# A change to a kernel

A Trainium2 kernel in raw Bass. Each change is traced through the code before it is run; then its result is given, and at the end why.

## The inputs

From the reference program:

~~~python
D_MODEL = 1024
BATCH = 1
SEQ = 256
DEPTH = 2
DEC_BATCH = 1
DEC_SEQ = 2048
PAST_LEN = 256
GRID_W = 64
HEAD_DIM = 64
N_GROUPS = 4
GROUP_W = D_MODEL // N_GROUPS
A_HEADS = GROUP_W // HEAD_DIM
A_KV = max(1, A_HEADS // 2)
B_HEADS = GROUP_W // HEAD_DIM
C_HEADS = GROUP_W // HEAD_DIM
D_HEADS = GROUP_W // HEAD_DIM
WINDOW = 128
QBLK = 128
NA_ROWS = 8
NA_COLS = 16
NA_QCOLS = 16
NA_KCOLS = 32
NCB = GRID_W // NA_QCOLS
CHUNK = 64
ROPE_BASE = 10000.0
EPS = 1e-6
NEG = -1e30
LB_FLOOR = 1e-30
IN_WIDTHS = (GROUP_W, A_KV * HEAD_DIM, A_KV * HEAD_DIM, GROUP_W,
             GROUP_W, GROUP_W, GROUP_W, GROUP_W,
             GROUP_W, GROUP_W, GROUP_W, GROUP_W,
             GROUP_W, GROUP_W, GROUP_W, GROUP_W, GROUP_W)
IN_WIDTH = sum(IN_WIDTHS)
kernel_name = 'hybrid_diffusion_parallel_heads_step'
_drawn_inputs = setup_inputs
def setup_inputs(seed: int = 0) -> dict:
    key = jax.random.key(seed)
    ks = jax.random.split(key, 20)
    nrm = jax.random.normal
    f32 = jnp.float32
    ret_init = jnp.log(2.0 ** (5.0 + jnp.arange(C_HEADS, dtype=f32)) - 1.0)
    return {
        'x_prompt': nrm(ks[0], (BATCH, SEQ, D_MODEL), f32),
        'x_sample': nrm(ks[1], (DEC_BATCH, DEC_SEQ, D_MODEL), f32),
        'c': nrm(ks[2], (DEC_BATCH, D_MODEL), f32),
        'cache_win_k': nrm(ks[3], (DEC_BATCH, DEPTH, PAST_LEN, A_KV, HEAD_DIM), f32),
        'cache_win_v': nrm(ks[4], (DEC_BATCH, DEPTH, PAST_LEN, A_KV, HEAD_DIM), f32),
        'cache_na_k': nrm(ks[5], (DEC_BATCH, DEPTH, PAST_LEN, B_HEADS, HEAD_DIM), f32),
        'cache_na_v': nrm(ks[6], (DEC_BATCH, DEPTH, PAST_LEN, B_HEADS, HEAD_DIM), f32),
        'state_ret': nrm(ks[7], (DEC_BATCH, DEPTH, 2, C_HEADS, HEAD_DIM, HEAD_DIM), f32),
        'state_hgrn': nrm(ks[8], (DEC_BATCH, DEPTH, 2, D_HEADS, HEAD_DIM, HEAD_DIM), f32),
        'c_ctx': nrm(ks[9], (D_MODEL,), f32),
        'w_ada': nrm(ks[10], (DEPTH, D_MODEL, 3 * D_MODEL), f32) * D_MODEL ** -0.5,
        'b_ada': nrm(ks[11], (DEPTH, 3 * D_MODEL), f32) * 0.02,
        'g_pre': 1.0 + 0.02 * nrm(ks[12], (DEPTH, D_MODEL), f32),
        'g_post': 1.0 + 0.02 * nrm(ks[13], (DEPTH, D_MODEL), f32),
        'w_in': nrm(ks[14], (DEPTH, D_MODEL, IN_WIDTH), f32) * D_MODEL ** -0.5,
        'w_out': nrm(ks[15], (DEPTH, D_MODEL, D_MODEL), f32) * D_MODEL ** -0.5,
        'attn_sink': nrm(ks[16], (DEPTH, A_HEADS), f32) * 0.5,
        'na_rpb': nrm(ks[17], (DEPTH, B_HEADS, 2 * NA_ROWS - 1, 2 * NA_COLS - 1), f32) * 0.1,
        'ret_decay_logit': ret_init[None, None, :] + 0.1 * nrm(ks[18], (DEPTH, 2, C_HEADS), f32),
        'hgrn_lb_logit': nrm(ks[19], (DEPTH, 2, D_HEADS * HEAD_DIM), f32) * 0.5,
    }
def setup_inputs(seed=0):
    import zlib
    import numpy as np
    out = dict(_drawn_inputs(seed))
    spreads = {}
    factors = {'state_hgrn': 8.0, 'g_post': 3.558, 'attn_sink': 8.0, 'na_rpb': 8.0}
    for name, (base, spread) in spreads.items():
        noise = np.random.default_rng([zlib.crc32(name.encode()), seed]).standard_normal(out[name].shape)
        drawn = base * np.exp(spread * noise) if base else spread * noise
        out[name] = __import__('jax').numpy.asarray(drawn.astype(out[name].dtype))
    for name, factor in factors.items():
        out[name] = (out[name] * factor).astype(out[name].dtype)
    return out
~~~

## The kernel

This version passes the check below. Parts that the changes do not touch are left out, as marked.

~~~python
from contextlib import ExitStack
import numpy as np
import concourse.bass as bass
from concourse import mybir
F32 = mybir.dt.float32
BF16 = mybir.dt.bfloat16
ALU = mybir.AluOpType
ACT = mybir.ActivationFunctionType
AX_X = mybir.AxisListType.X
P = 128
D_MODEL = 1024
KC = D_MODEL // P
DEPTH = 2
CTX, LAT, PAST = 256, 2048, 256
CT = CTX // P
NT = (CTX + LAT) // P
HD = 64
HEADS = 4
GW = HEADS * HD
# ... lines 20 to 22 left out
ROW_W = IN_W + 2 * GW
NP = NT // 2
# ... lines 25 to 33 left out
AHEAD = 2
# ... lines 35 to 40 left out
KEY_COL = (0, 8, 24, 32)
# ... lines 42 to 44 left out
BAND_W = 15 * 32
BAND_N = 3 * 16 * HEADS * BAND_W
# ... lines 47 to 50 left out
def shape_constants():
    t = np.arange(P)
    low = (t[:, None] >= 0)
    before = t[:, None] < t[None, :]
# ... lines 55 to 101 left out
    rope = np.zeros((CTX + LAT + PAST, 2, HD), np.float32)
# ... lines 103 to 113 left out
def made(n, units=0):
    return n * (units + AHEAD)
class Steps:
    def __init__(self, eng, sem, base):
        self.eng, self.sem, self.base, self.n = eng, sem, base, 0
    def mark(self, ins):
        ins.then_inc(self.sem, 1)
        self.n += 1
    def wait(self):
        self.eng.wait_ge(self.sem, self.base + self.n)
BAND_LOADS = DEPTH * (9 + 1 + 9)
class Own:
    def __init__(self, eng, sem):
        self.eng, self.sem, self.n = eng, sem, 0
    def mark(self, ins):
        ins.then_inc(self.sem, 1)
        self.n += 1
    def wait(self):
        self.eng.wait_ge(self.sem, self.n)
# ... lines 133 to 198 left out
        self.turned = self.by_act = self.by_dve = self.weighed = 0
# ... lines 200 to 202 left out
    made = {}
# ... lines 204 to 252 left out
def build(nc, ins, outs):
# ... lines 254 to 256 left out
    rows = nc.dram_tensor("projected", (NT * P, ROW_W), F32, kind="Internal").ap()
    mixed = nc.dram_tensor("mixed", (NT * P, D_MODEL), F32, kind="Internal").ap()
    gate_row = nc.dram_tensor("gate_row", (2, D_MODEL), F32, kind="Internal").ap()
    bands = nc.dram_tensor("bands", (DEPTH * BAND_N,), F32, kind="Internal").ap()
# ... lines 261 to 282 left out
    ps = arena.enter_context(nc.psum_tensor("ps", [P, 8, GRP], F32))
# ... lines 284 to 289 left out
        a.name, a.cq, a.ck, a.cv, a.cg, a.col, a.k_w = name, cq, ck, cv, cg, col, keys
# ... lines 291 to 294 left out
        a.out_t = sb(s, f"{name}_out_t", [P, 2, GW])
# ... lines 296 to 345 left out
        a.name, a.stage, a.col = name, stage, col
        a.raw = sb(s, f"{name}_raw", [P, 2, stream_w])
# ... lines 348 to 353 left out
        a.out_t = sb(s, f"{name}_out_t", [P, 2, GW])
# ... lines 355 to 359 left out
        ret = scan(s, "ret", RET, 4 * GW, 2 * GW, 2 * GW)
        ret.rope_t = sb(s, "ret_rope_t", [P, 2, 2 * HD])
        ret.rope_b = sb(s, "ret_rope_b", [P, 2, 2 * HD])
        ret.tmp = sb(s, "ret_tmp", [P, 2 * GW])
        ret.x = sb(s, "ret_x", [P, 2, 2 * GW])
        ret.xT = sb(s, "ret_xT", [P, 2, 4, P])
        ret.qd = sb(s, "ret_qd", [P, 2, 2, 2, P])
        ret.p = sb(s, "ret_p", [P, 2, 2, 2, P])
# ... lines 368 to 425 left out
    def settled(eng):
        eng.sem_inc(passed, 1)
# ... lines 428 to 433 left out
    scored, nm_ready, e_ready, weighed, out_ready = (
# ... lines 435 to 438 left out
    ret.lay, hg.lay = (lambda l: 2 * l), (lambda l: 2 * l + 1)
# ... lines 440 to 442 left out
    ret.stored = hg.stored = pair("scan_stored")
    ret.val_in = hg.val_in = pair("scan_val_in")
# ... lines 445 to 447 left out
        a.b_in, a.raw_in = pair(f"{a.name}_b_in"), pair(f"{a.name}_raw_in")
        a.tab_in, a.turned, a.p_done, a.p_ready, a.o_done, a.x_ready, a.f_step = (
            sem(f"{a.name}_{x}") for x in ("tab_in", "turned", "p_done", "p_ready", "o_done", "x_ready", "f_step"))
    ret.b_step, ret.x_step, ret.qd_ready = sem("ret_b_step"), sem("ret_x_step"), sem("ret_qd_ready")
# ... lines 452 to 462 left out
    def load_w(sp, l, g):
        src = w_in[l].rearrange("(k p) n -> p k n", p=P)
        if g >= 2:
            sp.wait_ge(proj_done, W_USED[l, g - 2])
        if g < NG - 1:
            sp.dma_start(w_sb[:, g % 2], src[:, :, g * GRP:(g + 1) * GRP]).then_inc(w_loaded[g % 2], 16)
        else:
            for at, frm in ((0, IN_W - GW), (GW, IN_W - GRP)):
                sp.dma_start(w_sb[:, 1, :, at:at + GW], src[:, :, frm:frm + GW]).then_inc(w_loaded[1], 16)
    def scores_of(hp):
        return ps[:, 2 + 2 * hp:4 + 2 * hp, :].rearrange("p a n -> p (a n)")
    TURN_BANK, OUT_BANK = 6, 7
# ... lines 475 to 478 left out
    def tok(t):
        return bass.ds(t * P, P)
# ... lines 481 to 496 left out
    def tiles(eng, pre, post):
        pre(0, 0, 0)
        pre(0, 1, 0)
        post(0, 0, 0)
        pre(1, 0, 1)
        post(0, 1, 0)
        with eng.Fori(1, NP - 1) as i:
            pre(i, 1, 1)
            post(i, 0, 1)
            pre(i + 1, 0, 1)
            post(i, 1, 1)
        pre(NP - 1, 1, 1)
        post(NP - 1, 0, 1)
        post(NP - 1, 1, 1)
# ... lines 511 to 514 left out
    def _(sp):
# ... lines 516 to 521 left out
        sp.dma_start(lb_raw[:, 0, :], lb_in[0:1, :].broadcast_to([P, 2 * GW])).then_inc(lb_loaded, 16)
        for d in range(1, DEPTH):
            sp.dma_start(lb_raw[:, d, :], lb_in[d:d + 1, :].broadcast_to([P, 2 * GW])).then_inc(lb_loaded, 16)
        for l in range(DEPTH):
# ... lines 526 to 535 left out
            for t in range(NT):
                if t >= 2:
                    sp.wait_ge(x_turned, l * NT + t - 1)
                sp.dma_start(xt[:, t % 2], x_all[tok(t), :] if l == 0 else streams[l, tok(t), :]).then_inc(x_in[t % 2], 16)
            load_w(sp, l, 2)
            gate(sp, l, PROJECT)
            for a in (win, nei):
                plan = ATT[l, a.name]
                def load_key(item):
                    k = plan.key_at[item]
                    if k >= 4:
                        if a is win:
                            sp.wait_ge(k_rot, l * SLOT_N + k - 3)
                        else:
                            sp.wait_ge(turned_in, plan.use[plan.key_use[plan.keys[k - 4]]].turned)
                    if item[0] == "r":
                        cb, g = item[1:]
                        src = grid_ap(rows, ROW_W, 4 * g, KEY_COL[cb], 4, 32, a.ck, GW)
                    elif item[0] == "p" or item[1] >= NT:
                        src = a.cache_k[l, item[1] % NT * P:(item[1] % NT + 1) * P, :]
                    else:
                        src = rows[tok(item[1]), a.ck:a.ck + a.k_w]
                    sp.dma_start(a.k_raw[:, k % 4], src).then_inc(k_in[k % 4], 16)
                    if a is win:
                        sp.dma_start(a.rope_t[:, k % 4], rope_in[tok(item[1]), :]).then_inc(k_in[k % 4], 16)
                def load_value(item):
# ... lines 562 to 570 left out
                    if item[0] == "p" or t >= NT:
                        src = a.cache_v[l, t % NT * P:(t % NT + 1) * P, :]
                    else:
                        src = rows[tok(t), a.cv:a.cv + a.k_w]
                    if a is win:
                        sp.dma_start(a.v[:, t, :], src).then_inc(k_in[k % 4], 16)
                    else:
                        sp.dma_start((a.v_past if item[0] == "p" else a.v_own)[:, t, :], src).then_inc(v_fixed, 16)
                def load_query(tau):
                    b = tau % 2
                    if tau >= 2:
                        if a is win:
                            sp.wait_ge(q_rot, l * NT + tau - 1)
                        else:
                            sp.wait_ge(turned_in, plan.use[plan.query_use[tau - 2]].turned)
                    sp.dma_start(a.q_raw[:, b], tok_rows(rows, a, tau, a.cq, GW, ROW_W)).then_inc(q_in[b], 16)
                    if a is win:
                        sp.dma_start(a.rope_q[:, b], rope_in[tok(tau), :]).then_inc(q_in[b], 16)
                def load_gate(tau):
                    if tau >= 2:
                        sp.wait_ge(out_ready, plan.tile + tau - 1)
                    sp.dma_start(a.gate_t[:, tau % 2], tok_rows(rows, a, tau, a.cg, GW, ROW_W)).then_inc(gate_in[tau % 2], 16)
                def load_bias(kind, ck):
# ... lines 594 to 597 left out
                    for r, (first, rel) in enumerate(BAND_AT[kind]):
                        src = bass.AP(tensor=bands.tensor, offset=l * BAND_N + ck * 16 * HEADS * BAND_W + rel * 32,
# ... lines 600 to 602 left out
                if a is win:
                    sp.dma_start(win_mask[:, :], cols("window")).then_inc(mask_in, 16)
                    sp.dma_start(sink[:, :], sink_in[l:l + 1, :].broadcast_to([P, HEADS])).then_inc(mask_in, 16)
# ... lines 606 to 635 left out
            for a in (ret, hg):
                if a is ret:
                    sp.dma_start(lg[:, :], decay_in[bass.ds(l, 1), :].broadcast_to([P, 2 * HEADS])).then_inc(a.tab_in, 16)
# ... lines 639 to 648 left out
                for d, state in enumerate((a.sf, a.sb)):
                    for g, src in enumerate(state_ap(st_ret if a is ret else st_hgrn, l, d)):
                        sp.dma_start(state[:, 1, g * HD:(g + 1) * HD], src).then_inc(a.s_in, 16)
                def load_back(i, b, c):
                    t = back_tile(i, b)
                    u = l * NT + 2 * i + b
                    v = a.lay(l) * NT + 2 * i + b
                    sp.wait_ge(a.bk_ready, made(1, v - 1))
                    sp.wait_ge(a.bkv_done, made(1, v - 1))
                    settled(sp)
                    if a is ret:
                        sp.dma_start(a.braw[:, b], rows[tok(t), C_CK:C_CK + 2 * GW]).then_inc(a.b_in[b], 16)
                        sp.dma_start(a.rope_b[:, b], rope_in[tok(t), :]).then_inc(a.b_in[b], 16)
                    else:
                        sp.dma_start(a.braw[:, b, 0:GW], rows[tok(t), C_LF + GW:C_LF + 2 * GW]).then_inc(a.b_in[b], 16)
                        sp.dma_start(a.braw[:, b, GW:2 * GW], rows[tok(t), C_DI:C_DI + GW]).then_inc(a.b_in[b], 16)
                        sp.dma_start(a.braw[:, b, 2 * GW:3 * GW], rows[tok(t), C_KD + GW:C_KD + 2 * GW]).then_inc(a.b_in[b], 16)
                backward(sp, load_back)
                with sp.Fori(0, NP) as i:
                    for b in range(2):
                        t = 2 * i + b
                        v = a.lay(l) * NT + t
                        sp.wait_ge(a.kf_ready, made(1, v - 1))
                        if a is ret:
                            sp.wait_ge(a.x_ready, made(1, l * NT + t - 1))
                            settled(sp)
                            sp.dma_start(a.raw[:, b, 0:2 * GW], rows[tok(t), C_CQ:C_CV]).then_inc(a.raw_in[b], 16)
                            sp.dma_start(a.rope_t[:, b], rope_in[tok(t), :]).then_inc(a.raw_in[b], 16)
                        else:
                            sp.wait_ge(a.e_done, made(8, l * NT + t - 1))
                            settled(sp)
                            sp.dma_start(a.raw[:, b, 0:3 * GW], rows[tok(t), C_DQ:C_DG]).then_inc(a.raw_in[b], 16)
                            sp.dma_start(a.raw[:, b, 5 * GW:7 * GW], rows[tok(t), C_KD:C_KD + 2 * GW]).then_inc(a.raw_in[b], 16)
                        if a is ret:
                            sp.wait_ge(a.out_ready, made(1, v - 1))
# ... lines 684 to 686 left out
                        settled(sp)
                        if a is ret:
                            sp.dma_start(a.raw[:, b, 2 * GW:4 * GW], rows[tok(t), C_CV:C_CV + 2 * GW]).then_inc(a.val_in[b], 16)
                        else:
                            sp.dma_start(a.raw[:, b, 3 * GW:5 * GW], rows[tok(t), C_DG:C_DG + 2 * GW]).then_inc(a.val_in[b], 16)
# ... lines 692 to 694 left out
            for c in range(2):
                sp.dma_start(gp_sb[:, c], gate_row[c:c + 1, :].broadcast_to([P, D_MODEL])).then_inc(wo_in, 16)
            with sp.Fori(0, NP) as i:
                for b in range(2):
                    t = 2 * i + b
                    sp.wait_ge(mx_turned, made(1, l * NT + t - 1))
                    sp.dma_start(mx_t[:, b], mixed[tok(t), :]).then_inc(mx_in[b], 16)
                    sp.wait_ge(y_ready, made(1, l * NT + t - 1))
                    sp.dma_start(xo_t[:, b], x_all[tok(t), :] if l == 0 else streams[l, tok(t), :]
                                 ).then_inc(xo_in[b], 16)
# ... lines 705 to 710 stand in the diff
        for l in range(DEPTH):
            for ck, col in enumerate((0, 16, 48)):
                at = KEY_COL[COL_KIND.index(ck)]
                first = [min(max(col + c - 8, 0), GRID_W - NA_COLS) for c in range(16)]
                runs = [(c, 1) for c in range(16)] if ck != 1 else [(0, 16)]
                if ck == 0:
                    runs = [(c, 1) for c in range(8)] + [(8, 8)]
                if ck == 2:
                    runs = [(0, 8)] + [(c, 1) for c in range(8, 16)]
                for c, n in runs:
                    rel = first[c] - (col + c) + 15
                    dst = bass.AP(tensor=bands.tensor, offset=l * BAND_N + (ck * 16 + c) * HEADS * BAND_W + first[c] - at,
                                  ap=[[HEADS * BAND_W + 1, n], [32, HEADS * 15], [1, NA_COLS]])
                    pool.dma_start(dst, rpb_in[l, :, rel:rel + NA_COLS].unsqueeze(0).broadcast_to([n, HEADS * 15, NA_COLS])
                                   ).then_inc(band_in, 16)
        for l in range(DEPTH):
# ... lines 727 to 734 left out
            def store_piece(g, t):
                p = PIECES[l, g, t]
                piece_out(pool, p)
                if g < 7:
                    pool.dma_start(rows[tok(t), g * GRP:(g + 1) * GRP], row_t[:, p.slot]).then_inc(row_stored[p.slot], 16)
                else:
                    pool.dma_start(rows[tok(t), C_DG:C_DG + GRP], row_t[:, p.slot]).then_inc(row_stored[p.slot], 16)
                if g == 6:
                    pool.dma_start(rows[tok(t), C_KD:C_KD + GRP], kd_t[:, p.bounds % 2]).then_inc(kd_stored[p.bounds % 2], 16)
            def all_stored(g, t):
                p = PIECES[l, g, t]
                for n in range(p.n - STAGING + 1, p.n + 1):
                    pool.wait_ge(row_stored[PIECES[n].slot], PIECES[n].stored)
# ... lines 748 to 754 left out
            for a in (win, nei):
# ... lines 756 to 760 left out
                def store_out(tau):
                    pool.wait_ge(out_ready, plan.tile + tau + 1)
                    pool.dma_start(tok_rows(mixed, a, tau, a.col, GW, D_MODEL), a.out_t[:, tau % 2]
                                   ).then_inc(mixed_stored[tau % 2], 16)
                for slot in range(1, 2 * NT + 1):
                    store_piece(*PROJ_ORDER[a.name][slot - 1])
                    if slot % 2 == 1 and slot >= 3:
                        store_out((slot - 3) // 2)
                store_out(NT - 1)
                all_stored(*PROJ_ORDER[a.name][-1])
                if a is win:
                    for dst, at, n in ((out_nk, C_BK, GW), (out_nv, C_BV, GW)):
                        pool.dma_start(dst[l], rows[0:CTX, at:at + n]).then_inc(kv_saved, 16)
                    pool.wait_ge(kv_saved, 64 * l + 64)
                for b in range(2):
                    pool.wait_ge(mixed_stored[b], 16 * ((plan.tile + NT) // 2))
                gate(pool, l, a.stage)
            for g, t in PROJ_ORDER["rest"]:
                store_piece(g, t)
            all_stored(*PROJ_ORDER["rest"][-1])
# ... lines 781 to 793 stand in the diff
                for d, state in enumerate((a.sf, a.sb)):
                    for g, dst in enumerate(state_ap(out_ret if a is ret else out_hgrn, l, d)):
                        pool.dma_start(dst, state[:, 0, g * HD:(g + 1) * HD]).then_inc(a.s_saved, 16)
                for b in range(2):
                    pool.wait_ge(a.stored[b], 16 * NP * (a.lay(l) + 1))
                pool.wait_ge(a.s_saved, 64 * (a.lay(l) + 1))
                settled(pool)
                gate(pool, l, a.stage)
            with pool.Fori(0, NP) as i:
                for b in range(2):
                    t = 2 * i + b
                    pool.wait_ge(y_ready, made(1, l * NT + t + 1))
                    settled(pool)
                    pool.dma_start(streams[bass.ds(l + 1, 1), tok(t), :].rearrange("a p n -> p (a n)"), y_t[:, b]
                                   ).then_inc(y_stored[b], 16)
            for b in range(2):
                pool.wait_ge(y_stored[b], 16 * (l + 1) * NP)
            settled(pool)
            gate(pool, l, OUTPUT)
    @block.tensor
    def _(pe):
        pe.wait_ge(consts_in, 48)
        pe.sem_inc(mx_turned, AHEAD)
        pe.sem_inc(y_done, AHEAD)
        for name in (ret.bkv_done, ret.kv_done):
            pe.sem_inc(name, AHEAD)
        for name in (ret.turned, ret.p_done, ret.o_done, hg.x_ready, hg.f_turned):
            pe.sem_inc(name, AHEAD)
        for name in (hg.p_done, hg.o_done):
            pe.sem_inc(name, AHEAD * HEADS)
        pe.sem_inc(hg.e_done, AHEAD * 8)
        pe.wait_ge(setup, SETUP_DVE)
        for l in range(DEPTH):
# ... lines 827 to 869 left out
            for a in (win, nei):
# ... lines 871 to 875 left out
                def prep(slot):
# ... lines 877 to 879 left out
                    for item in plan.preps[slot]:
                        if item[0] == "q":
# ... lines 882 to 886 left out
                            src, n = (a.q_rope if a is win else a.q_raw)[:, b], 2
                        else:
# ... lines 889 to 893 left out
                            src, n = (a.k_rope if a is win else a.k_raw)[:, k % 4], a.k_w // P
# ... lines 895 to 997 left out
            def back_ret(i, b, c):
# ... lines 999 to 1001 left out
                pe.wait_ge(ret.bs_ready, made(1, v - 1))
                outer(ret.kd[:, b], ret.braw[:, b, GW:2 * GW], b, b).then_inc(ret.bkv_done, 1)
            backward(pe, back_ret)
            def turn_ret(i, b, c):
                u = l * NT + 2 * i + b
                v = ret.lay(l) * NT + 2 * i + b
                pe.wait_ge(ret.x_ready, made(1, u + 1))
# ... lines 1009 to 1011 left out
                last.then_inc(ret.turned, 1)
            def products_ret(i, b, c):
# ... lines 1014 to 1016 left out
                pe.wait_ge(ret.p_ready, made(1, u))
# ... lines 1018 to 1023 left out
                pe.wait_ge(ret.kf_ready, made(1, v + 1))
                pe.wait_ge(ret.val_in[b], 16 * (ret.lay(l) * NP + i + 1))
                pe.wait_ge(ret.sf_ready, made(1, v))
                outer(ret.kd[:, b], ret.raw[:, b, 2 * GW:3 * GW], 6, b).then_inc(ret.kv_done, 1)
                pe.wait_ge(ret.p_ready, made(1, u + 1))
                pe.wait_ge(ret.qd_ready, made(1, u + 1))
# ... lines 1030 to 1078 left out
            def products_hg(i, b, c):
                u = l * NT + 2 * i + b
                v = hg.lay(l) * NT + 2 * i + b
                def weights(h):
# ... lines 1083 to 1088 left out
                    for blk in range(2):
                        at = slice(blk * 64, (blk + 1) * 64)
                        other = slice((1 - blk) * 64, (2 - blk) * 64)
# ... lines 1092 to 1129 left out
            def turn_mixed(i, b, c):
                u = l * NT + 2 * i + b
                pe.wait_ge(mx_in[b], 16 * (l * NP + i + 1))
# ... lines 1133 to 1151 left out
    def _(act):
        act.sem_inc(mT_act, AHEAD)
        act.sem_inc(yr_ready, AHEAD)
        for name in (ret.xT_ready, ret.sb_ready, ret.r_ready):
            act.sem_inc(name, AHEAD)
        act.sem_inc(hg.f_exp, AHEAD)
        act.sem_inc(hg.d_ready, AHEAD * 8)
        act.sem_inc(hg.p_ready, AHEAD * HEADS)
# ... lines 1160 to 1164 left out
        for l in range(DEPTH):
            gate(act, l, MODULATE)
            def rstd(x, b, steps, ready, junk):
                steps.mark(nc.scalar.activation(junk, x, ACT.Square, accum_out=stat[:, b, 0:1]))
                steps.wait()
                steps.mark(nc.scalar.activation(stat[:, b, 1:2], stat[:, b, 0:1], ACT.Ln, bias=eps[:, 0:1],
                                                scale=1.0 / D_MODEL))
                steps.wait()
                nc.scalar.activation(stat[:, b, 2:3], stat[:, b, 1:2], ACT.Exp, scale=-0.5).then_inc(ready, 1)
            def x_rstd(t):
                act.wait_ge(x_in[t % 2], 16 * (l * NP + t // 2 + 1))
# ... lines 1176 to 1184 left out
            def take_piece(g, t):
                p = PIECES[l, g, t]
                act.wait_ge(proj_done, p.n + 1)
                if p.n >= STAGING:
                    act.wait_ge(row_stored[p.slot], p.stored - 16)
# ... lines 1190 to 1214 left out
            for a in (win, nei):
                plan = ATT[l, a.name]
                def take_prep(slot):
                    use = plan.use["prep", slot]
                    act.wait_ge(turned_in, use.turned)
                    at = 0
                    for item in plan.preps[slot]:
# ... lines 1222 to 1231 left out
                        src = ps[:, TURN_BANK, at * P:(at + n) * P]
# ... lines 1233 to 1235 left out
                def take_turned(u, f):
                    use = plan.use["t", u, f]
                    n = len(fills_of(plan.near(u // 2) + CT)[f]) * P
                    act.wait_ge(turned_in, use.turned)
# ... lines 1240 to 1244 left out
                def exps(u):
# ... lines 1246 to 1249 left out
                    if u >= 2:
                        last_fill = len(fills_of(plan.near((u - 2) // 2) + CT)) - 1
                        act.wait_ge(turned_in, plan.use["t", u - 2, last_fill].turned)
# ... lines 1253 to 1278 left out
            def norm_stats(a, b, u, v):
# ... lines 1280 to 1282 left out
                steps.wait()
# ... lines 1284 to 1305 left out
            def take_x(i, b, c):
                u = l * NT + 2 * i + b
                v = ret.lay(l) * NT + 2 * i + b
                act.wait_ge(ret.turned, made(1, u + 1))
                act.wait_ge(ret.p_done, made(1, u - 1))
                act.wait_ge(ret.qd_ready, made(1, u - 1))
# ... lines 1312 to 1319 left out
            def decay_back(i, b, c):
                u = l * NT + 2 * i + b
                v = hg.lay(l) * NT + 2 * i + b
                act.wait_ge(hg.turned, u + 1)
                act.wait_ge(hg.bs_ready, made(1, v - 1))
                nc.scalar.activation(hg.ed[:, b], ps[:, b, 0:GW + 2], ACT.Exp).then_inc(hg.ready, 1)
            backward(act, decay_back)
            def take_hg(i, b, c):
                u = l * NT + 2 * i + b
                v = hg.lay(l) * NT + 2 * i + b
                act.wait_ge(hg.x_ready, made(1, u + 1))
# ... lines 1331 to 1345 left out
            def weights_hg(i, b, c):
                u = l * NT + 2 * i + b
                v = hg.lay(l) * NT + 2 * i + b
                for h in range(HEADS):
                    act.wait_ge(hg.tc_ready, made(HEADS, u) + h + 1)
                    act.wait_ge(hg.o_done, made(HEADS, u) + h - 1)
                    for blk in range(2):
                        at, other = slice(blk * 64, (blk + 1) * 64), slice((1 - blk) * 64, (2 - blk) * 64)
                        nc.scalar.activation(hg.p[at, h % 2, at], hg.tc[at, h % 2, :], ACT.Copy)
                        last = nc.scalar.activation(hg.p[at, h % 2, other], ps[at, 4 + h % 2, (SLOTS + 1) * 64:(SLOTS + 2) * 64],
                                                    ACT.Copy)
                    last.then_inc(hg.p_ready, 1)
                norm_stats(hg, b, u, v)
            tiles(act, take_hg, weights_hg)
            gate(act, l, HGRN)
            def turned(i, b, c):
# ... lines 1362 to 1366 left out
            def y_rstd(i, b, c):
                u = l * NT + 2 * i + b
                steps = Steps(act, yr_step, u * 2)
                act.wait_ge(y_done, made(1, u + 1))
                act.wait_ge(y_stored[b], 16 * (l * NP + i))
                rstd(ps[:, 4 + 2 * b:6 + 2 * b, :], b, steps, yr_ready,
                     y_t[:, b].rearrange("p (k n) -> p k n", n=GRP))
            tiles(act, turned, y_rstd)
            gate(act, l, OUTPUT)
    @block.vector
    def _(dve):
        dve.sem_inc(mT_dve, AHEAD)
# ... lines 1379 to 1385 stand in the diff
        dve.sem_inc(hg.gated, AHEAD)
        dve.sem_inc(hg.tc_ready, AHEAD * HEADS)
        nc.vector.memset(eps[:, :], EPS)
        nc.vector.memset(ones[:, :], 1.0)
        dve.wait_ge(consts_in, 48)
        nc.vector.memset(neg_t[:, :], NEG).then_inc(neg_ready, 1)
        dve.wait_ge(lb_loaded, 16 * DEPTH)
        steps = Steps(dve, setup, 0)
        steps.mark(nc.vector.tensor_tensor(lbd[:, 0], lb_raw[:, 0], lb_raw[:, 1], ALU.max))
        steps.wait()
# ... lines 1396 to 1399 left out
        steps.mark(nc.vector.tensor_tensor(lb_raw[:, 0], lb_raw[:, 0], lb_raw[:, 1], ALU.add))
        steps.mark(nc.vector.tensor_scalar(cond_e[:, :, :], cond_e[:, :, :], 1.0, None, ALU.add))
        steps.wait()
        steps.mark(nc.vector.reciprocal(oml[:, 0], lb_raw[:, 0]))
        steps.mark(nc.vector.reciprocal(cond_e[:, :, :], cond_e[:, :, :]))
        steps.wait()
# ... lines 1406 to 1408 left out
        steps.wait()
        steps.mark(nc.vector.tensor_scalar(lbd[:, :, :], lbd[:, :, :], LB_FLOOR, None, ALU.max))
        steps.wait()
        steps.mark(nc.vector.tensor_scalar(oml[:, :, :], lbd[:, :, :], -1.0, 1.0, ALU.mult, ALU.add))
        assert steps.n == SETUP_DVE, steps.n
        own = Own(dve, dve_step)
        for l in range(DEPTH):
            dve.wait_ge(modw_in, 48 * (l + 1))
            dve.wait_ge(wa_used, (l + 1) * KC)
            own.mark(nc.vector.tensor_tensor(
                mod[:, :, :], ps[:, 0, 0:6 * KC].rearrange("p (n c) -> p n c", c=2),
                mod_w[:, 0:3 * KC].unsqueeze(2).broadcast_to([P, 3 * KC, 2]), ALU.add))
            own.wait()
            own.mark(nc.vector.tensor_scalar(mod[:, KC:2 * KC, :], mod[:, KC:2 * KC, :], 1.0, None, ALU.add))
            own.wait()
            nc.vector.tensor_tensor(mod[:, KC:3 * KC, :], mod[:, KC:3 * KC, :],
                                    mod_w[:, 3 * KC:5 * KC].unsqueeze(2).broadcast_to([P, 2 * KC, 2]), ALU.mult
# ... lines 1426 to 1437 left out
            def take_piece(g, t):
# ... lines 1439 to 1445 left out
                own.wait()
                own.mark(nc.vector.reciprocal(e, e))
                own.wait()
# ... lines 1449 to 1452 left out
                own.wait()
                own.mark(nc.vector.tensor_tensor(f_t[:, 0, :], e, lbd[:, l, :], ALU.add))
                own.wait()
# ... lines 1456 to 1460 left out
                nc.vector.tensor_tensor(out, e, f_t[:, 1, :], ALU.add).then_inc(piece_dve, 1)
# ... lines 1462 to 1471 left out
            def rotate(src, tab, cos_t, sin_t, heads):
# ... lines 1473 to 1476 left out
                for s in range(2):
                    x = src.rearrange("p (h f s n) -> p h f s n", f=2, s=2, n=nf)[:, :, :, 1 - s, :]
                    y = sin_t.rearrange("p (h f s n) -> p h f s n", f=2, s=2, n=nf)[:, :, :, s, :]
                    sin = tab[:, HD:2 * HD].rearrange("p (f s n) -> p f s n", f=2, s=2)[:, :, s, :].unsqueeze(1)
                    own.mark(nc.vector.tensor_tensor(y, x, sin.broadcast_to([P, heads, 2, nf]), ALU.mult))
                own.wait()
            for a in (win, nei):
                plan = ATT[l, a.name]
                first_gate = plan.tile // 2
                def rotate_key(item):
# ... lines 1487 to 1491 left out
                    if k >= 4:
                        dve.wait_ge(turned_in, plan.use[plan.key_use[plan.keys[k - 4]]].turned)
                    rotate(a.k_raw[:, k % 4], a.rope_t[:, k % 4], cos_t, sin_t, 2)
                    nc.vector.tensor_tensor(a.k_rope[:, k % 4], cos_t, sin_t, ALU.add).then_inc(k_rot, 1)
                def rotate_query(tau):
# ... lines 1497 to 1500 left out
                    if tau >= 2:
                        dve.wait_ge(turned_in, plan.use[plan.query_use[tau - 2]].turned)
                    rotate(a.q_raw[:, b], a.rope_q[:, b], a.rot_cos[:, :], a.rot_sin[:, :], HEADS)
                    nc.vector.tensor_tensor(a.q_rope[:, b].rearrange("t (p k n) -> t k p n", k=2, n=HD),
                                            a.rot_cos[:, :].rearrange("t (k p n) -> t k p n", k=2, n=HD),
                                            a.rot_sin[:, :].rearrange("t (k p n) -> t k p n", k=2, n=HD), ALU.add).then_inc(q_rot, 1)
# ... lines 1507 to 1516 left out
                def maxima(u):
# ... lines 1518 to 1522 left out
                    own.wait()
                    highest = st[:, MX, pair_at]
                    if n:
# ... lines 1526 to 1537 left out
                        own.wait()
# ... lines 1539 to 1544 left out
                    if p == 1:
                        dve.wait_ge(nm_ready, plan.unit + u + 1)
                        nc.vector.tensor_tensor(st[:, SK], st[:, NM], neg_sink[:, 1], ALU.add).then_inc(sink_ready, 1)
                def take_turned(u):
                    use = plan.use["t", u, 1]
                    dve.wait_ge(turned_in, use.turned)
# ... lines 1551 to 1554 left out
                def weigh_gates(tau):
# ... lines 1556 to 1558 left out
                    if a is win:
                        own.mark(nc.vector.tensor_tensor(st[:, DN], st[:, D1], st[:, ES], ALU.add))
                        own.wait()
                        total = st[:, DN]
                    own.mark(nc.vector.reciprocal(st[:, RD], total))
                    own.wait()
# ... lines 1565 to 1569 left out
                def finish(tau):
# ... lines 1571 to 1573 left out
                    own.wait()
                    nc.vector.tensor_tensor(a.out_t[:, b], ps[:, OUT_BANK, 0:GW], a.gate_t[:, b], ALU.mult).then_inc(out_ready, 1)
                if a is win:
                    dve.wait_ge(mask_in, 32 * (l + 1))
                    own.mark(nc.vector.tensor_copy(neg_sink[:, 1].rearrange("t (p k) -> t p k", k=2), by_pair(a, sink[:, :])))
                    own.wait()
                    own.mark(nc.vector.tensor_scalar(neg_sink[:, 0], neg_sink[:, 1], -1.0, None, ALU.mult))
                    own.wait()
# ... lines 1582 to 1600 left out
            def rope(steps, dst, src, tab, tmp, heads):
                nf = HD // 4
                cos = tab[:, 0:HD].unsqueeze(1).broadcast_to([P, heads, HD])
                steps.mark(nc.vector.tensor_tensor(dst.rearrange("p (h n) -> p h n", n=HD),
                                                   src.rearrange("p (h n) -> p h n", n=HD), cos, ALU.mult))
                for s in range(2):
                    x = src.rearrange("p (h f s n) -> p h f s n", f=2, s=2, n=nf)[:, :, :, 1 - s, :]
                    y = tmp.rearrange("p (h f s n) -> p h f s n", f=2, s=2, n=nf)[:, :, :, s, :]
                    sin = tab[:, HD:2 * HD].rearrange("p (f s n) -> p f s n", f=2, s=2)[:, :, s, :].unsqueeze(1)
                    steps.mark(nc.vector.tensor_tensor(y, x, sin.broadcast_to([P, heads, 2, nf]), ALU.mult))
                steps.wait()
                return nc.vector.tensor_tensor(dst, dst, tmp, ALU.add)
            def heads_of(x):
                return x.rearrange("p (h n) -> p h n", n=HD)
            def begin_states(a):
                dve.wait_ge(a.s_saved, 64 * a.lay(l))
                nc.vector.memset(a.sf[:, 0, :], 0.0)
                nc.vector.memset(a.sb[:, 0, :], 0.0).then_inc(states_clear, 1)
                dve.wait_ge(states_clear, a.lay(l) + 1)
                dve.wait_ge(a.s_in, 64 * (a.lay(l) + 1))
                settled(dve)
            def back_state(a, steps, i, b, c, bank, decay):
                steps.wait()
                dve.wait_ge(a.bs_ready, made(1, a.lay(l) * NT + 2 * i + b))
# ... lines 1625 to 1627 left out
                dve.wait_ge(a.bkv_done, made(1, a.lay(l) * NT + 2 * i + b + 1))
                steps.wait()
# ... lines 1630 to 1633 left out
                last.then_inc(a.bs_ready, 1)
# ... lines 1635 to 1644 left out
            def scaled_ret(i, b):
                v = ret.lay(l) * NT + 2 * i + b
                dve.wait_ge(ret.r_ready, made(1, v + 1))
                dve.wait_ge(ret.val_in[b], 16 * (ret.lay(l) * NP + i + 1))
                dve.wait_ge(ret.stored[b], 16 * (ret.lay(l) * NP + i))
                steps = Steps(dve, ret.b_step, l * NT * 6 + NT * 5 + 2 * i + b)
                steps.mark(nc.vector.tensor_tensor(heads_of(ret.out_t[:, b]), heads_of(ret.o_c[:, b]),
                                                   ret.st[:, b, 3].unsqueeze(2).broadcast_to([P, HEADS, HD]), ALU.mult))
                steps.wait()
                nc.vector.tensor_tensor(ret.out_t[:, b], ret.out_t[:, b], ret.raw[:, b, 3 * GW:4 * GW], ALU.mult
                                        ).then_inc(ret.out_ready, 1)
# ... lines 1656 to 1671 left out
            for h in range(HEADS):
# ... lines 1673 to 1676 left out
                nc.vector.tensor_tensor(dmat[:, h % 2, h // 2], dtmp[:, 0], dtmp[:, 1], ALU.add).then_inc(dm_step, 1)
# ... lines 1678 to 1681 left out
            def back_ret(i, b, c):
                u = l * NT + 2 * i + b
                v = ret.lay(l) * NT + 2 * i + b
                steps = Steps(dve, ret.b_step, l * NT * 6 + (2 * i + b) * 5)
                dve.wait_ge(ret.b_in[b], 32 * (l * NP + i + 1))
                dve.wait_ge(ret.bkv_done, made(1, v - 1))
                steps.wait()
                steps.mark(rope(steps, ret.x[:, b, 0:GW], ret.braw[:, b, 0:GW], ret.rope_b[:, b], ret.tmp[:, 0:GW], HEADS))
                steps.wait()
                nc.vector.tensor_tensor(heads_of(ret.kd[:, b]), heads_of(ret.x[:, b, 0:GW]),
                                        key_decay[:, 1].unsqueeze(2).broadcast_to([P, HEADS, HD]), ALU.mult
# ... lines 1693 to 1708 stand in the diff
                                        key_decay[:, 0].unsqueeze(2).broadcast_to([P, HEADS, HD]), ALU.mult
                                        ).then_inc(ret.kf_ready, 1)
            def rest_ret(i, b, c):
                u = l * NT + 2 * i + b
                v = ret.lay(l) * NT + 2 * i + b
                steps = Steps(dve, ret.f_step, u * 3)
                if b == 1:
                    scaled_ret(i, 0)
                elif not (isinstance(i, int) and i == 0):
                    scaled_ret(i - 1, 1)
# ... lines 1719 to 1722 left out
                last.then_inc(ret.qd_ready, 1)
                dve.wait_ge(ret.p_done, made(1, u + 1))
                nc.vector.tensor_tensor(ret.p[:, b].rearrange("p h g n -> p h (g n)"), ps[:, 2:4, 0:2 * P],
                                        dmat[:, :, :, :].rearrange("p h g n -> p h (g n)"), ALU.mult).then_inc(ret.p_ready, 1)
# ... lines 1727 to 1732 left out
                steps.wait()
                steps.mark(nc.vector.tensor_scalar(st[:, 0], st[:, 0], 1.0 / HD, None, ALU.mult))
                steps.wait()
                dve.wait_ge(ret.out_ready, made(1, v - 1))
                nc.vector.tensor_tensor(ret.o_c[:, b].rearrange("p (g a n) -> p g a n", g=2, a=2), o,
                                        pairs(st[:, 0]).unsqueeze(3).broadcast_to([P, 2, 2, HD]), ALU.subtract).then_inc(ret.ready, 1)
                forward_state(ret, u, v, c, lambda g: pair_decay[:, 0, g:g + 1])
                dve.wait_ge(ret.ready, made(1, v + 1))
                dve.wait_ge(ret.var_ready, made(1, v - 1))
                steps.mark(nc.vector.tensor_tensor(ret.o_sq[:, b], ret.o_c[:, b], ret.o_c[:, b], ALU.mult))
# ... lines 1743 to 1749 stand in the diff
            begin_states(hg)
            def back_hg(i, b, c):
                u = l * NT + 2 * i + b
                v = hg.lay(l) * NT + 2 * i + b
                steps = Steps(dve, hg.b_step, l * NT * 7 + 2 * i + b)
                dve.wait_ge(hg.ready, made(1, v + 1))
                dve.wait_ge(hg.b_in[b], 48 * (l * NP + i + 1))
                dve.wait_ge(hg.bkv_done, made(1, v - 1))
                nc.vector.tensor_tensor(hg.kd[:, b], hg.ed[:, b, 0:GW], hg.braw[:, b, 2 * GW:3 * GW], ALU.mult
                                        ).then_inc(hg.bk_ready, 1)
                back_state(hg, steps, i, b, c, b, lambda g: hg.ed[:, b, GW + g:GW + g + 1])
            backward(dve, back_hg)
            def decays_hg(i, b, c):
                u = l * NT + 2 * i + b
                v = hg.lay(l) * NT + 2 * i + b
                dve.wait_ge(hg.raw_in[b], 32 * (l * NP + i + 1))
                dve.wait_ge(hg.f_exp, made(1, u + 1))
                dve.wait_ge(hg.kv_done, made(1, v - 1))
                nc.vector.tensor_tensor(hg.kd[:, b], hg.ed[:, b, 0:GW], hg.raw[:, b, 5 * GW:6 * GW], ALU.mult
                                        ).then_inc(hg.kf_ready, 1)
# ... lines 1770 to 1772 left out
                nc.vector.tensor_tensor(hg.ks[:, b], x[:, 2:4], x[:, 4:6], ALU.add)
                for d in range(2):
# ... lines 1775 to 1777 left out
                    for lv in range(LEVELS):
                        for out, src, half in ((hg.q, x[:, 0:2], 1 - d), (hg.k, x[:, 2 + 2 * d:4 + 2 * d], d)):
                            def part(y):
                                return y.rearrange("p g (m f s) -> p g m f s", f=2, s=2 ** lv)[:, :, :, half, :]
                            last = nc.vector.tensor_tensor(part(out[:, b, :, lv]), part(decays[:, :, lv]), part(src), ALU.mult)
                last.then_inc(hg.qk_ready, 1)
            def scaled_hg(i, b):
                v = hg.lay(l) * NT + 2 * i + b
                dve.wait_ge(hg.r_ready, made(1, v + 1))
                dve.wait_ge(hg.stored[b], 16 * (hg.lay(l) * NP + i))
                nc.vector.tensor_tensor(heads_of(hg.out_t[:, b]), heads_of(hg.o_c[:, b]),
                                        hg.st[:, b, 3].unsqueeze(2).broadcast_to([P, HEADS, HD]), ALU.mult
                                        ).then_inc(hg.out_ready, 1)
            def rest_hg(i, b, c):
                u = l * NT + 2 * i + b
                v = hg.lay(l) * NT + 2 * i + b
                steps = Steps(dve, hg.f_step, l * NT * 7 + NT + (2 * i + b) * 6)
                if b == 1:
                    scaled_hg(i, 0)
                elif not (isinstance(i, int) and i == 0):
                    scaled_hg(i - 1, 1)
                for h in range(HEADS):
# ... lines 1800 to 1804 left out
                    steps.wait()
                    dve.wait_ge(hg.p_ready, made(HEADS, u) + h - 1)
# ... lines 1807 to 1809 left out
                dve.wait_ge(hg.out_ready, made(1, v - 1))
# ... lines 1811 to 1813 left out
                nc.vector.tensor_tensor(hg.o_c[:, b], o, hg.raw[:, b, 3 * GW:4 * GW], ALU.mult).then_inc(hg.gated, 1)
                steps.wait()
                steps.mark(nc.vector.tensor_tensor(hg.o_sq[:, b], hg.o_sq[:, b], hg.o_sq[:, b], ALU.mult))
                steps.wait()
# ... lines 1818 to 1821 left out
            def turned(i, b, c):
# ... lines 1823 to 1827 left out
            def residual(i, b, c):
# ... lines 1829 to 1832 left out
                dve.wait_ge(xo_in[b], 16 * (l * NP + i + 1))
# ... lines 1834 to 1836 left out
                steps.wait()
                nc.vector.tensor_tensor(y_t[:, b], y_t[:, b], xo_t[:, b], ALU.add).then_inc(y_ready, 1)
# ... lines 1839 to 1878 left out
~~~

## The check

Each version is built for the chip and then run in the instruction-level simulator with its race detector on. The run must end, and the outputs must be finite and agree with the reference within bounds. A version can fail by a data race, a semaphore race, a deadlock, NaN or inf, wrong values, a read of memory that it has not written, or a refusal by the build. The simulator fills memory that was never written with NaN and refuses most reads of bytes that still belong to an earlier tile.

## Change 1, to the kernel above

~~~diff
--- before.py
+++ after.py
@@ -705,6 +705,7 @@
             gate(sp, l, OUTPUT)
     @block.gpsimd
     def _(pool):
+        pool.sem_inc(ret.x_ready, AHEAD)
         pool.wait_ge(neg_ready, 1)
         pool.dma_start(bands.rearrange("(p n) -> p n", p=P), neg_t[:, :]).then_inc(band_clear, 16)
         pool.wait_ge(band_clear, 16)
@@ -781,13 +782,39 @@
             for b in range(2):
                 pool.wait_ge(kd_stored[b], 16 * (NT // 2) * (l + 1))
             gate(pool, l, REST)
+            def rope_ret(i, b, c):
+                u = l * NT + 2 * i + b
+                steps = Steps(pool, ret.x_step, u * 3)
+                x, src, tab = ret.x[:, b], ret.raw[:, b, 0:2 * GW], ret.rope_t[:, b]
+                pool.wait_ge(ret.raw_in[b], 32 * (l * NP + i + 1))
+                pool.wait_ge(ret.turned, made(1, u - 1))
+                pool.wait_ge(ret.kf_ready, made(1, ret.lay(l) * NT + 2 * i + b - 1))
+                steps.wait()
+                pool.wait_ge(ret.x_ready, made(1, u))
+                settled(pool)
+                steps.mark(nc.gpsimd.tensor_tensor(x.rearrange("p (h n) -> p h n", n=HD), src.rearrange("p (h n) -> p h n", n=HD),
+                                                   tab[:, 0:HD].unsqueeze(1).broadcast_to([P, 2 * HEADS, HD]), ALU.mult))
+                for s in range(2):
+                    other = src.rearrange("p (h f s n) -> p h f s n", f=2, s=2, n=HD // 4)[:, :, :, 1 - s, :]
+                    y = ret.tmp[:, :].rearrange("p (h f s n) -> p h f s n", f=2, s=2, n=HD // 4)[:, :, :, s, :]
+                    sin = tab[:, HD:2 * HD].rearrange("p (f s n) -> p f s n", f=2, s=2)[:, :, s, :].unsqueeze(1)
+                    steps.mark(nc.gpsimd.tensor_tensor(y, other, sin.broadcast_to([P, 2 * HEADS, 2, HD // 4]), ALU.mult))
+                steps.wait()
+                nc.gpsimd.tensor_tensor(x, x, ret.tmp[:, :], ALU.add).then_inc(ret.x_ready, 1)
+            def store_ret(i, b, c):
+                pool.wait_ge(ret.out_ready, made(1, ret.lay(l) * NT + 2 * i + b + 1))
+                settled(pool)
+                pool.dma_start(mixed[tok(2 * i + b), ret.col:ret.col + GW], ret.out_t[:, b]).then_inc(ret.stored[b], 16)
             for a in (ret, hg):
-                with pool.Fori(0, NP) as i:
-                    for b in range(2):
-                        t = 2 * i + b
-                        pool.wait_ge(a.out_ready, made(1, a.lay(l) * NT + t + 1))
-                        settled(pool)
-                        pool.dma_start(mixed[tok(t), a.col:a.col + GW], a.out_t[:, b]).then_inc(a.stored[b], 16)
+                if a is ret:
+                    tiles(pool, rope_ret, store_ret)
+                else:
+                    with pool.Fori(0, NP) as i:
+                        for b in range(2):
+                            t = 2 * i + b
+                            pool.wait_ge(a.out_ready, made(1, a.lay(l) * NT + t + 1))
+                            settled(pool)
+                            pool.dma_start(mixed[tok(t), a.col:a.col + GW], a.out_t[:, b]).then_inc(a.stored[b], 16)
                 pool.wait_ge(a.sf_ready, made(1, (a.lay(l) + 1) * NT))
                 pool.wait_ge(a.bs_ready, made(1, (a.lay(l) + 1) * NT))
                 settled(pool)
@@ -1379,7 +1406,7 @@
         dve.sem_inc(y_ready, AHEAD)
         for name in (ret.bk_ready, ret.bs_ready, ret.kf_ready, ret.sf_ready, ret.var_ready, ret.out_ready):
             dve.sem_inc(name, AHEAD)
-        for name in (ret.x_ready, ret.qd_ready, ret.p_ready):
+        for name in (ret.qd_ready, ret.p_ready):
             dve.sem_inc(name, AHEAD)
         dve.sem_inc(ret.ready, AHEAD)
         dve.sem_inc(hg.qk_ready, AHEAD)
@@ -1693,16 +1720,9 @@
                                         ).then_inc(ret.bk_ready, 1)
                 back_state(ret, steps, i, b, c, b, lambda g: pair_decay[:, 1, g:g + 1])
             backward(dve, back_ret)
-            def rope_ret(i, b, c):
+            def keys_ret(i, b, c):
                 u = l * NT + 2 * i + b
                 v = ret.lay(l) * NT + 2 * i + b
-                steps = Steps(dve, ret.x_step, u * 3)
-                dve.wait_ge(ret.raw_in[b], 32 * (l * NP + i + 1))
-                dve.wait_ge(ret.turned, made(1, u - 1))
-                dve.wait_ge(ret.kf_ready, made(1, v))
-                steps.wait()
-                rope(steps, ret.x[:, b], ret.raw[:, b, 0:2 * GW], ret.rope_t[:, b], ret.tmp[:, :], 2 * HEADS
-                     ).then_inc(ret.x_ready, 1)
                 dve.wait_ge(ret.x_ready, made(1, u + 1))
                 dve.wait_ge(ret.kv_done, made(1, v - 1))
                 nc.vector.tensor_tensor(heads_of(ret.kd[:, b]), heads_of(ret.x[:, b, GW:2 * GW]),
@@ -1743,7 +1763,7 @@
                 steps.wait()
                 nc.vector.reduce_sum(st[:, 1], heads_of(ret.o_sq[:, b]), AX_X).then_inc(ret.var_ready, 1)
                 settled(dve)
-            tiles(dve, rope_ret, rest_ret)
+            tiles(dve, keys_ret, rest_ret)
             scaled_ret(NP - 1, 1)
             gate(dve, l, RET)
             dve.wait_ge(hg.tab_in, 80 * (l + 1))
~~~

### Trace

1. Hunks in order.
 - Pool prologue: `pool.sem_inc(ret.x_ready, AHEAD)`, so the initial credit of 2 moves to the Pool engine.
 - Pool, per layer: new `rope_ret` reads `ret.raw`, `ret.rope_t`, writes `ret.x[:, b]` and `ret.tmp`, uses `ret.x_step`, `ret.x_ready`. New `store_ret` sends `ret.out_t` to `mixed`. For `ret`, the `Fori` of stores becomes `tiles(pool, rope_ret, store_ret)`; `hg` keeps its loop.
 - Vector prologue: `ret.x_ready` leaves the credit list.
 - Vector: `rope_ret` becomes `keys_ret`, without the rotation and its waits.
 - Vector: `tiles(dve, keys_ret, rest_ret)`.

2. Credits and step counts. `made(1, k)` is k + 2. `x_ready` starts at 2, now from Pool alone, and one increment follows per tile, also from Pool. `pool.wait_ge(ret.x_ready, made(1, u))` asks 2 at u = 0, 3 at u = 1, 37 at u = 35, each the number present after tile u-1. `Steps(pool, ret.x_step, u * 3)` makes three marks: one cosine product and two sine products. Tile u begins at 3u and waits for 3u + 3 before the final add. The last tile of layer 0, u = 17, ends at 54, where layer 1 begins at u = 18. The counts agree.

3. Operand legality. The four new instructions work on SBUF F32 tiles: `ret.x`, `ret.tmp`, and `ret.raw`/`ret.rope_t`, all 128 partitions. The Trainium skill's GPSIMD page bars PSUM operands; none is used. The source is 8 heads of 64, matching `2 * HEADS`; the sine view is 8 x 2 x 16. The same-engine reads of `tmp` and `x` are preceded by `steps.wait()`, so the page's warning about consecutive Pool instructions is met. This closes.

4. Reuse within the forward pass. Before Pool overwrites `ret.x[:, b]` at u, two readers of tile u-2 must be done. The PE transposes signal `ret.turned`, and Pool asks `made(1, u - 1)` = u + 1, which includes tile u-2. The Vector read for `ret.kd` signals `kf_ready`, and Pool asks the same distance. `ret.tmp` has one copy, and the wait for x_ready `made(1, u)` means that tile u-1's add has completed. The sync engine reloads raw slot b only after `a.x_ready` reaches `made(1, l * NT + t - 1)`, so tile t-2 has been rotated. Forward against forward is ordered.

5. Who else writes `ret.tmp` and `ret.x`? The Vector engine's `back_ret` does: `rope(steps, ret.x[:, b, 0:GW], ret.braw[:, b, 0:GW], ret.rope_b[:, b], ret.tmp[:, 0:GW], HEADS)`. It then reads `ret.x[:, b, 0:GW]` to make `ret.kd`. Formerly the forward rotation was on the same engine, after `backward(dve, back_ret)`, with a step wait. Is Pool's first forward rotation still held behind the last backward tiles?
 Layer 0, u = 0, v = 0, values asked by Pool:
 - `ret.raw_in[0]` >= 32;
 - `ret.turned` >= 1, with 2 present from PE's prologue;
 - `ret.kf_ready` >= 1, with 2 present from Vector's prologue;
 - `x_step` >= 0;
 - `ret.x_ready` >= 2, present from Pool's own prologue.
 Only `raw_in` carries any recent event.

6. What does `raw_in[0]` = 32 imply? The sync engine finishes issuing `load_back` first. For the last backward tile, number 17, it asks `bk_ready` and `bkv_done` for `made(1, 16)` = 18, meaning 16 backward tiles done, 0 to 15. Tile 17 has only just had its data requested, and tile 16 may be in work. Then the forward loop at t = 0 asks `kf_ready` >= 1 and `x_ready` >= 1, both true, and issues the raw and rope_t loads. Nothing here waits for backward tiles 16 and 17. The left-out lines 684 to 686 follow those loads; the body of `backward` is also left out, but `load_back` shows the waits per tile. `settled(sp)` only increments `passed`.
 So Pool's tile 0 can write all 512 columns of `ret.tmp` and `ret.x[:, 0]` while Vector writes `ret.tmp[:, 0:256]` for tile 17 and uses `ret.x[:, 0, 0:256]` for tile 16. The timing is close: tile 17's load and tile 0's raw load are issued one after the other. Pool's tile 1 has the same exposure on `ret.x[:, 1]`. No semaphore joins the two engines: a write-write and a read-write conflict in SBUF.

7. Layer 1 repeats it at v = 36. Pool asks `kf_ready` >= 37, which earlier passes supply, whereas no wait names that layer's `bk_ready`. Vector's backward tiles of layer 1 against Pool's forward tiles of layer 0 are ordered, because `keys_ret` waited for each `x_ready`.

8. The interleave of stores and rotations. Pool's `tiles` order is pre 0, pre 1, post 0, pre 2, post 1. `post(0, 0, 0)` is `store_ret`, asking `ret.out_ready` >= `made(1, 1)` = 3, with 2 from the prologue. The increment for tile 0 comes from `scaled_ret(0, 0)`. Vector calls that in `rest_ret` only under `if b == 1`, so in `post(0, 1, 0)`; in `rest_ret(0, 0)` the `elif` is false since i is the integer 0.
 Vector's order is keys 0, keys 1, rest 0, keys 2, rest 1. Keys 2 waits for `ret.x_ready` >= `made(1, 3)` = 5. Pool has given 2 + 2 = 4, and gives the fifth in `pre(1, 0, 1)`, after `post(0, 0, 0)`.

9. Does any other increment break that circle? Up to the end of layer 0's `ret` stage, `ret.out_ready` is incremented by Vector's prologue and by `scaled_ret`; the prologue amount is counted already. `x_ready` now has Pool as its only source. So Pool at store 0 waits for Vector's rest 1, and Vector at keys 2 waits for Pool's pre 2: a cycle on every schedule. In the earlier code stores were on Pool but rotations on Vector, so no such cycle existed. This is a second fault, and it would stop layer 0 at its third forward tile.

10. Remaining places. The final `scaled_ret(NP - 1, 1)` still follows `tiles` on Vector, matching Pool's last store; it is never reached. Store slots b and `mixed` rows per tile are as before.

11. Weighing. Two faults: the unordered use of `ret.tmp` and `ret.x` between Vector's last backward tiles and Pool's first forward rotation, and the cycle at forward tile 2. The cycle is certain on any schedule that gets there. The conflict comes earlier in the run, at forward tiles 0 and 1, and the absence of an ordering there does not depend on timing; the race detector is on. The forecast is a data race reported first, with the hang as the strong alternative should the detector stay silent until the run stops.

Verdict before the run: it fails with a data race (chance of passing: 2 in 100).

### Result

The version failed with a data race.

~~~text
RaceCondition: Single-core race (core 0)
WRITE(ret_x) without proper synchronization with prior op READ(ret_x) which is DVE instruction #1385, but this WRITE is only synchronized with DVE instructions through #1377.
Prior Instruction I-24600 : DVE TensorTensor wait:S[ret_b_step]>=R[DVE_tmp_24597] out=[dt.float32@ret_kd_set:[[512, 128], [1, 256]]] in=[dt.float32@ret_x_set:[[1024, 128], [1, 256]], dt.float32@key_decay_set+4:[[8, 128], [1, 4], [0, 64]]] op=AluOpType.mult  update:S[scan_bk_ready]++1
Current Instruction I-2765 :  PL TensorTensor out=[dt.float32@ret_x_set:[[1024, 128], [1, 512]]] in=[dt.float32@ret_raw_set:[[2048, 128], [1, 512]], dt.float32@ret_rope_t_set:[[256, 128], [0, 8], [1, 64]]] op=AluOpType.mult  update:S[ret_x_step]++1
~~~

## Trying a fix

Step 6 found this: PL I-2765 overwrites `ret_x` while DVE #1385, I-24600, reads it for `scan_bk_ready`; synchronization reaches only #1377. Pool needs the last backward increment. Steps 8 and 9's circle also remains, so each store must move one forward tile later.

~~~diff
--- before.py
+++ after.py
@@ -808,5 +808,12 @@
             for a in (ret, hg):
                 if a is ret:
-                    tiles(pool, rope_ret, store_ret)
+                    def store_previous(i, b, c):
+                        if b == 1:
+                            store_ret(i, 0, c)
+                        elif not (isinstance(i, int) and i == 0):
+                            store_ret(i - 1, 1, c)
+                    pool.wait_ge(ret.bk_ready, made(1, (ret.lay(l) + 1) * NT))
+                    tiles(pool, rope_ret, store_previous)
+                    store_ret(NP - 1, 1, 1)
                 else:
                     with pool.Fori(0, NP) as i:
~~~

The wait asks 20 in layer 0 and 56 in layer 1, the counts after all backward tiles, so both `ret.x` and `ret.tmp` are free. Store 0 now follows rotation 2, which lets Vector reach `scaled_ret(0, 0)`; the final store follows the loop, keeping 18 per layer. The remaining risk is a left-out wait or a semaphore ordering that formerly rested on the waits removed from Vector. It weighs little, because `hg` uses similar counts. Chance of passing: 85 in 100.

The patched version failed with a data race.

~~~text
PsumBankConflict: PSUM bank conflict (core 0): PE WRITE(ps) and the earlier DVE READ(ps) both use PSUM bank 1, partitions 0-31, and nothing orders them: the earlier instruction is DVE instruction #1396 and engine PE is only synchronized with DVE instructions through #1393. Two engines may not access one 2048-byte PSUM bank within the same 32-partition quadrant at the same time, reads included and whether or not their bytes overlap (here partitions 0-127 on DVE and 0-127 on PE): the bank is one single-ported RAM per partition and the hardware does not arbitrate. On trn2 the NEFF runs to completion and NRT reports TRAINIUM_NC_ERROR_TYPE_PSUM_COLLISION (NRT_EXEC_COMPLETED_WITH_ERR, code 1004), a colliding read can return corrupted data and a colliding Activation or DVE write is mostly dropped; measured for every pairing of a PE write, an Activation read or write and a DVE read or write in one block, clean across quadrants and across banks. Order the two with a semaphore wait, or put them on different banks. (neuron-cc's scheduler fences such pairs, in a pass concourse does not run; Tile
~~~

### A second try, on top of the first

The `ret_x` race is gone and another ordering, hidden by it, is missing; the first wait stopped too early. The printed part of the message, cut after `Tile`, names a PE write to PSUM bank 1 after DVE read #1396, with PE synchronized through #1393. DVE #1385, the earlier message's key product, is likely tile 16's and #1393 tile 17's, whose `bk_ready` Pool now awaits. After it, `back_state` reads bank b = 1, fed by `outer(..., b, b)`, and only its `last` increments `bs_ready`. PE reaches `turn_ret`, the likely writer, on Pool's `x_ready`; change 1 removed the Vector increment that came after those reads. Waiting for the last `bs_ready` covers the product and the bank reads, because `back_state` puts it on the last bank read, which follows the product on the same engine. One wait before Pool's rotations passes this to PE and then Activation.

~~~diff
--- before.py
+++ after.py
@@ -813,5 +813,5 @@
                         elif not (isinstance(i, int) and i == 0):
                             store_ret(i - 1, 1, c)
-                    pool.wait_ge(ret.bk_ready, made(1, (ret.lay(l) + 1) * NT))
+                    pool.wait_ge(ret.bs_ready, made(1, (ret.lay(l) + 1) * NT))
                     tiles(pool, rope_ret, store_previous)
                     store_ret(NP - 1, 1, 1)
~~~

`bs_ready` starts at 2 and gains one per backward tile, so the wait asks 20 and then 56, as Pool's existing final wait does. Backward work does not need forward rotations of its own layer, so no new circle forms. In the forward pass `p_ready`, `qd_ready` and `sf_ready` still hold PE behind Vector's reads. A further dependence on the old `x_ready` in left-out lines, or the delayed stores, which may not have run yet, remains the risk. Chance of passing: 84 in 100.

The patched version passed the check.

The run confirms that the `bs_ready` wait and the delayed stores together pass the check; the patched version was not run on a chip. The patch cures the fault, since rotations again follow all backward work. It gives up storing a tile within its own forward slot and keeps the rotations on Pool. No run tested the store hunk alone or met the cycle. The second try guessed at left-out lines for the writer and for the tile numbers.

## Why change 1 failed

Moving the rotation off Vector took it out from behind the waits that Vector passes in `backward(dve, back_ret)`, which had ordered it after the backward tiles' use of `ret.x` and `ret.tmp`. On Pool its `steps.wait()` counts only Pool's forward marks on `ret.x_step`, so it proves nothing of Vector's last backward tiles. The rule comes from the code and the messages: a moved writer needs a wait that covers the last reads and writes, by the other engine, of what it overwrites.

The first run past that showed a second fault. The old `x_ready` came from Vector after its backward PSUM reads, so it also ordered PE behind them. Of the other engines' work, an increment moved to Pool carries only what Pool has awaited. `bk_ready` is signalled before a tile's state update and cannot vouch for it; `bs_ready` comes after it and can.

A chip would be exposed too: the Trainium skill's architecture page calls unsynced access to the same memory a real hazard, and its PSUM page says that hardware does not arbitrate two engines on one bank and quadrant. The store cycle, which no run reached, would stop a chip as well.

The trace in hindsight. The forecast was right. Steps 5 and 6 decided it: only `raw_in` carries a recent event, and tile 17's load proves tiles 0 to 15 alone. The result confirms the `ret.x` slot 0 conflict; it does not test `ret.tmp`, slot 1 or layer 1. Step 6 took the order of backward tiles with the body of `backward` left out. The trace followed the SBUF buffers but not the order that `x_ready` had carried to PE, so it did not foresee the PSUM bank conflict of the first try. The second fault of steps 8 and 9 holds in the code, not run: store 0 needs `out_ready` 3, while keys 2 needs `x_ready` 5 against 4. The patched version lacks it: store 0 now runs in the odd post, after tile 2's rotation, and `store_ret(NP - 1, 1, 1)` drains the last.

To carry over. When a stage moves to another engine, list every earlier phase that uses its scratch and output buffers, and check that a wait on the new engine, after subtracting initial credits, covers that phase's last tiles. Check too what else the moved increment ordered for its waiters, PSUM banks included. If that engine also drains results, match its interleave with the producer's delayed output.
